# A change to a kernel

A Trainium2 kernel in raw Bass. Each change is traced through the code before it is run; then its result is given, and at the end why.

## The inputs

From the reference program:

~~~python
D_MODEL = 1024
BATCH = 1
SEQ = 512
DEPTH = 2
DEC_BATCH = 8
DEC_SEQ = 4
PAST_LEN = 256
PAGE_SIZE = 128
N_EVEN = (DEPTH + 1) // 2
N_ODD = DEPTH // 2
A_WIDTH = D_MODEL // 4
A_KERNEL = 3
DIL_GROUPS = ((128, 1), (512, 4), (2048, 16))
N_GROUPS_B = len(DIL_GROUPS)
HEADS_PER_GROUP = 4
HEAD_DIM = 64
B_QKV = N_GROUPS_B * HEADS_PER_GROUP * HEAD_DIM
B_OUT = HEADS_PER_GROUP * HEAD_DIM
IN_COLS = 3 * A_WIDTH + 3 * B_QKV
MIX_OUT = A_WIDTH + B_OUT
C_WIDTH = D_MODEL
C_KERNEL = 31
N_EXPERT_GROUPS = 4
EXPERTS_PER_GROUP = 8
N_EXPERTS = N_EXPERT_GROUPS * EXPERTS_PER_GROUP
TOP_K_IN_GROUP = 2
D_EXPERT = D_MODEL // 4
RMS_EPS = 1e-6
LN_EPS = 1e-5
NEG_INF = -1e30
kernel_name = "hybrid_shortconv_dilated_conformer_hmoe_step"
~~~

The reference program's inputs, by name, type and shape:

~~~text
x_prompt: float32 [1, 512, 1024]
x_sample: float32 [8, 4, 1024]
state_shortconv: float32 [1, 8, 2, 256]
cache_kv_w128: float32 [1, 8, 128, 2, 4, 64]
cache_kv_w512: float32 [1, 8, 256, 2, 4, 64]
cache_kv_w2048: float32 [1, 8, 256, 2, 4, 64]
state_conformer: float32 [1, 8, 30, 1024]
g_mix: float32 [2, 1024]
g_ffn: float32 [2, 1024]
g_final: float32 [1024]
w_in: float32 [1, 1024, 3072]
conv_a_w: float32 [1, 3, 256]
w_out: float32 [1, 512, 1024]
w_pw1: float32 [1, 1024, 2048]
b_pw1: float32 [1, 2048]
dw_w: float32 [1, 31, 1024]
dw_b: float32 [1, 1024]
ln_g: float32 [1, 1024]
ln_b: float32 [1, 1024]
w_pw2: float32 [1, 1024, 1024]
b_pw2: float32 [1, 1024]
w_router_group: float32 [2, 1024, 4]
b_router_group: float32 [2, 4]
w_router_expert: float32 [2, 1024, 32]
b_router_expert: float32 [2, 32]
w_gate: float32 [2, 32, 1024, 256]
w_up: float32 [2, 32, 1024, 256]
w_down: float32 [2, 32, 256, 1024]
~~~

## The kernel

This version passes the check below. Parts that the changes do not touch are left out, as marked.

~~~python
from contextlib import ExitStack
import concourse.bass as bass
import numpy as np
from concourse import mybir
F32 = mybir.dt.float32
BF16 = mybir.dt.bfloat16
I32 = mybir.dt.int32
ALU = mybir.AluOpType
ACT = mybir.ActivationFunctionType
AX = mybir.AxisListType
P = 128
D = 1024
KD = D // P
SEQ = 512
DEC_B, DEC_T = 8, 4
SAMPLES = DEC_B * DEC_T
TOK = SEQ + SAMPLES
TILES = 5
HALF = TOK // 2
ROWS = [P, P, P, P, SAMPLES]
# ... lines 21 to 24 left out
EXPERTS = 32
EGROUPS = 4
JOB = 64
ASSIGNED = 2 * TOK
MORE = (ASSIGNED - 1) // JOB
# ... lines 30 to 36 stand in the diff
PW1_SLOT = (2, 3, 0, 1)
PART_AT = (2, 5, 7)
DVE_TAPS = (((0, 1, 17),), ((0, 17, 31),), ((2, 1, 25),), ((2, 25, 31), (3, 1, 10)), ((3, 10, 25),),
            ((3, 25, 31), (5, 1, 19)), ((5, 19, 31),), ())
UP = SEQ + CK - 1
US = DEC_T + CK - 1
KEYS = [128, 256, 64]
KOFF = [0, 128, 384]
CACHED = 448
KV = 2 * CACHED + 4 * 256
# ... lines 47 to 56 stand in the diff
V_BP1, V_DWB, V_LNG, V_LNB, V_CA, V_DW = 48, 64, 72, 80, 88, 94
V_RB = V_DW + KD * CK
V_RW = V_RB + 72
V_END = V_RW + 2 * KD * 64
A_HT = 0
A_QK = A_HT + KD * TOK
A_V = A_QK + 12 * TOK
A_GB = A_V + TILES * 768
A_U = A_GB + 2 * TOK
A_YT = A_U + 2 * 514 + 2 * 48
# ... lines 67 to 88 left out
M_ROW = M_R + 2560
M_JOB = M_ROW + 10 * JOB
M_G = 2 * SLOT
# ... lines 92 to 98 left out
M_GF = 2 * SLOT - D
ARENA = max(B_ROW + D, A_YT + 4 * TOK, M_EXT + 512)
def program(nc, x_in, w_mix0, kv_in, w_out, w_pw1, w_pw2, w_moe, smalls, consts, masks, rows, st_a, st_c,
            y_out, k_out, v_out, ua_p_out, ua_s_out, uc_p_out, uc_s_out):
    ctx = ExitStack()
    with ctx:
        def sb(name, shape, dt=F32):
            return ctx.enter_context(nc.sbuf_tensor(name, shape, dt))
# ... lines 107 to 113 stand in the diff
        sv = sb("sv", [P, V_END])
        ar = sb("ar", [P, ARENA])
        stat = sb("stat", [P, 3, 8])
        vec = sb("vec", [P, 64])
        mb = sb("mb", [P, P + 1280], BF16)
# ... lines 119 to 127 stand in the diff
            a = ar[0:parts, off:off + n]
            return a.rearrange(pat, **dims) if pat else a
        ident = cst[:, C_ID:C_ID + P]
        mean_of = cst[:, C_MEAN:C_MEAN + P]
        def bcast(ap, shape):
            return ap.to_broadcast(shape)
# ... lines 134 to 137 left out
        smalls_in = sem("smalls_in")
        dense_w = [sem(f"dense_w{c}") for c in range(4)]
        later_w = [sem(f"later_w{c}") for c in range(3)]
        wout_w = sem("wout_w")
# ... lines 142 to 149 stand in the diff
        pool_link = sem("pool_link")
        stats_set = sem("stats_set")
        root_ready = sem("root_ready")
        inv_ready = sem("inv_ready")
        xn_ready = sem("xn_ready")
        turned = sem("turned")
# ... lines 156 to 207 left out
        class Moe:
            def __init__(self):
# ... lines 210 to 218 left out
                self.places = sem("places")
                self.table = sem("table")
                self.tokens = sem("tokens")
# ... lines 222 to 227 stand in the diff
                self.rows_kept = sem("rows_kept")
                self.w_in = [sem(f"w_in_{u}") for u in range(MSLOTS)]
                self.gu_done = sem("gu_done")
                self.sg_ready = sem("sg_ready")
                self.act_ready = sem("act_ready")
                self.at_done = sem("at_done")
                self.at_kept = sem("at_kept")
# ... lines 235 to 246 stand in the diff
                self.gu = sem(f"ex_gu{n}")
                self.sg = sem(f"ex_sg{n}")
                self.act = sem(f"ex_act{n}")
                self.at = sem(f"ex_at{n}")
                self.atk = sem(f"ex_atk{n}")
                self.down = sem(f"ex_down{n}")
                self.kept = sem(f"ex_kept{n}")
                self.out = sem(f"ex_out{n}")
        moe, ex = Moe(), [Further(0), Further(1)]
# ... lines 256 to 271 left out
        sigm = view(B_SIG, 2 * TOK, "p (h t) -> p h t", h=2)
        std = view(B_STD, TOK)
        brow = view(B_SIG, D)
        win = [view(o, SAMPLES * CK, "p (b i j) -> p b i j", b=DEC_B, i=DEC_T) for o in (B_WIN, B_ROW)]
        gfin = view(M_GF, D)
        xg = [view(M_G + D * v, D) for v in range(3)]
        xt = view(M_XT, D, "p (k t) -> p k t", k=KD)
        sg = view(M_SG, P)
# ... lines 280 to 294 stand in the diff
            body(0, True, MSLOTS)
            with eng.Fori(1, EXPERTS // MSLOTS) as it:
                body(it, False, MSLOTS)
            body(EXPERTS // MSLOTS, False, EXPERTS % MSLOTS)
        def later(first, u):
            return not first or u > 0
# ... lines 301 to 337 left out
        def _(sp):
            sp.dma_start(cst[:, :], consts).then_inc(consts_in, 16)
            sp.dma_start(sv[:, :], smalls).then_inc(smalls_in, 16)
            for i in range(3):
                sp.wait_ge(x_in_done[i], 16)
            sp.dma_start(ring[:, 0, :], w_mix0[0]).then_inc(dense_w[0], 16)
# ... lines 344 to 350 stand in the diff
                sp.wait_ge(proj_done, m)
                sp.dma_start(ring[:, c, 0:n], kv_in[c, :, 0:n]).then_inc(later_w[c], 16)
            sp.wait_ge(proj_done, 23)
            sp.dma_start(ring[:, 3, 0:4096], w_out).then_inc(wout_w, 16)
            def experts(n):
                for u in (2, 0, 1, 3) if n == 0 else (0, 1, 2, 3):
                    if n == 0:
                        if u < 3:
                            sp.wait_ge(so_done, 1)
                        else:
                            sp.wait_ge(wo_done, TILES)
                    elif u < 2:
                        sp.wait_ge(z_done, 2 * KD)
# ... lines 364 to 387 stand in the diff
            sp.dma_start(cs[:, :, :, :], st_c).then_inc(state_c_in, 16)
            for c in range(2):
                sp.wait_ge(z_done, 4 * (c + 1))
                sp.dma_start(ring[:, PW1_SLOT[c], 0:4096], w_pw2[c]).then_inc(later_w[c], 16)
            sp.wait_ge(u_ready, KD)
# ... lines 393 to 410 stand in the diff
            pool.wait_ge(proj_done, 17)
            nc.gpsimd.memset(ring[:, 2, R_QBD:R_QBD + 1536], 0.0).then_inc(pool_link, 1)
            pool.wait_ge(pool_link, 2)
            made = 0
            for g in range(GROUPS):
                for r in range(2):
                    for hh in range(2):
                        for bb in range(2):
                            src = qkT[64 * hh:64 * hh + 64, 2 * g + r, SEQ:TOK].rearrange(
# ... lines 420 to 423 left out
                            nc.gpsimd.tensor_copy(dst, src).then_inc(qbd_made, 1)
# ... lines 425 to 430 left out
            for n in range(16):
# ... lines 432 to 435 left out
                if n:
                    pool.wait_ge(qz_ready, n)
                nc.gpsimd.tensor_copy(
# ... lines 439 to 490 stand in the diff
            def make_diags(n):
                o = V_DW + CK * PE_CONV[n]
                nc.gpsimd.tensor_tensor(diags(n), bcast(fold[:, None, :], [P, CK, 32]),
                                        bcast(sv[:, o:o + CK][:, :, None], [P, CK, 32]), ALU.mult
# ... lines 495 to 509 left out
        def _(act):
            for i in range(TILES):
                act.dma_start(X[0:ROWS[i], i, :], x_in[P * i:P * i + ROWS[i], :]).then_inc(x_in_done[i], 16)
            links = [0]
            def link(ins):
                links[0] += 1
                ins.then_inc(act_link, 1)
                act.wait_ge(act_link, links[0])
            def norm(call):
                act.wait_ge(stats_set, 1)
                xn = xn_of(call)
                for s, i in tiles_of(call):
# ... lines 522 to 539 left out
                    if call % 2:
                        act.wait_ge(xn_ready, TILES * call + s + 1)
                        act.dma_start(xn_dram[P * i:P * i + r, :], xn[0:r, i, :]).then_inc(moe.xn_out, 16)
            norm(0)
            for m in range(23):
# ... lines 545 to 570 left out
                if m == 17:
# ... lines 572 to 574 left out
                    act.dma_start(v_out[SEQ:TOK, :], vS[0:SAMPLES, 4, :]).then_inc(outs_done, 16)
# ... lines 576 to 613 left out
            def experts(n):
                act.wait_ge(moe.routers, n + 1)
                nc.scalar.activation(view(M_R, TOK).rearrange("p (h t) -> p h t", h=2), psum[:, 0:2, 0:HALF],
                                     ACT.Copy).then_inc(moe.routers_kept, 1)
                act.wait_ge(moe.gshift, n + 1)
                g4 = view(M_R + 724, 20)
                nc.scalar.activation(g4, g4, ACT.Exp).then_inc(moe.gexp, 1)
# ... lines 621 to 646 stand in the diff
                                                min_val=0, max_val=MORE)
                    chunks = count(0)
                    with act.If(chunks > 0):
                        before = count(1)
# ... lines 651 to 664 stand in the diff
                def body(it, first, jobs):
                    for u in range(jobs):
                        silu(it, u, first)
                        if later(first, u):
                            finish(it, u - 1, first)
                over_experts(act, body)
                finish(EXPERTS // MSLOTS, EXPERTS % MSLOTS - 1, False)
# ... lines 672 to 681 stand in the diff
            experts(0)
            norm(2)
            def keep_sconv(c):
                act.wait_ge(sconv_summed, c + 1)
                out = cT[:, c, SEQ:TOK]
# ... lines 687 to 718 left out
            act.dma_start(brow, rows[0:1, :].to_broadcast([P, D])).then_inc(row_in, 16)
# ... lines 720 to 738 left out
        def _(dve):
            links = [0]
            def link(ins):
                links[0] += 1
                ins.then_inc(dve_link, 1)
                dve.wait_ge(dve_link, links[0])
# ... lines 745 to 751 left out
            def norm(call, update):
# ... lines 753 to 757 left out
                for s in range(TILES + 1):
# ... lines 759 to 767 left out
                    if s:
                        t = order[s - 1]
                        r = ROWS[t]
                        for h in range(2):
                            dve.wait_ge(turned, 10 * call + 2 * (s - 1) + h + 1)
                            g = sv[:, V_GAIN + 8 * call + 4 * h:V_GAIN + 8 * call + 4 * h + 4]
                            nc.vector.tensor_tensor(
                                hT[:, 4 * h:4 * h + 4, P * t:P * t + r],
                                psum[:, turn_bank(call, s - 1, h), :].rearrange("p (k t) -> p k t", k=4)[:, :, 0:r],
                                bcast(g[:, :, None], [P, 4, r]), ALU.mult).then_inc(hT_ready, 1)
            norm(0, lambda i: None)
            dve.wait_ge(masks_in, 16)
            nc.vector.tensor_copy(mb[:, 0:P], ident).then_inc(masks_made, 1)
            nc.vector.tensor_copy(mb[:, P:3 * P], view(A_YT, 2 * P)).then_inc(masks_made, 1)
            for g in (1, 2):
                src = view(A_YT + 2 * P * g, 2 * P)
                o = 3 * P + 4 * P * (g - 1)
                nc.vector.tensor_copy(mb[:, o:o + 3 * P].rearrange("p (j k) -> p j k", j=3),
                                      bcast(src[:, 0:P][:, None, :], [P, 3, P])).then_inc(masks_made, 1)
                nc.vector.tensor_copy(mb[:, o + 3 * P:o + 4 * P], src[:, P:2 * P]).then_inc(masks_made, 1)
            dve.wait_ge(masks_made, 6)
            for c in range(2):
# ... lines 790 to 792 left out
                if c == 0:
                    dve.wait_ge(state_a_in, 16)
                    dve.wait_ge(pool_link, 1)
                nc.vector.tensor_tensor(uP[:, c, 2:2 + HALF], psum[:, b, 0:HALF], aIn[:, c, 0:HALF],
                                        ALU.mult).then_inc(u_made, 1)
                nc.vector.tensor_tensor(uP[:, c, 2 + HALF:2 + SEQ], psum[:, b + 1, 0:SEQ - HALF],
                                        aIn[:, c, HALF:SEQ], ALU.mult).then_inc(u_made, 1)
                nc.vector.tensor_tensor(
                    uS[:, c, :, 2:6], psum[:, b + 1, SEQ - HALF:HALF].rearrange("p (b t) -> p b t", b=DEC_B),
                    aIn[:, c, SEQ:TOK].rearrange("p (b t) -> p b t", b=DEC_B), ALU.mult).then_inc(u_made, 1)
# ... lines 803 to 806 left out
            nc.vector.tensor_reduce(vec[:, 0:1], ps, AX.X, ALU.max, negate=True).then_inc(ss_max, 1)
            dve.wait_ge(ss_exp, 1)
            link(nc.vector.reciprocal(vec[:, 2:3], vec[:, 1:2]))
            nc.vector.tensor_scalar(ps, ps, vec[:, 2:3], None, ALU.mult).then_inc(ss_norm, 1)
# ... lines 811 to 814 left out
            for c in range(2):
# ... lines 816 to 825 left out
                nc.vector.tensor_tensor(yT[:, c, :], yT[:, c, :], gB[:, c, :], ALU.mult).then_inc(ya_made, 1)
            dve.wait_ge(so_turned, 1)
            for r in range(2):
                for hh in range(2):
                    for bb in range(2):
                        c = P * (2 * bb + r)
                        src = psum[64 * hh:64 * hh + 64, 0, c:c + P].rearrange("p (q c) -> p q c", q=4)
# ... lines 833 to 835 left out
                        nc.vector.tensor_copy(dst, src[:, :, o:o + 4]).then_inc(so_kept, 1)
# ... lines 837 to 840 left out
            def normalise(n):
# ... lines 842 to 844 left out
                nc.vector.tensor_scalar(sc, sc, vec[:, 8 + n % 2:9 + n % 2], None, ALU.mult).then_inc(p_ready, 1)
# ... lines 846 to 850 left out
            def add_from_psum(call, done):
                def update(i):
# ... lines 853 to 861 left out
                    dve.wait_ge(done, s + 1)
                    nc.vector.tensor_tensor(X[0:r, i, :], X[0:r, i, :],
                                            psum[0:r, b:b + 2, :].rearrange("p b c -> p (b c)"), ALU.add
                                            ).then_inc(x_updated, 1)
                return update
# ... lines 867 to 878 stand in the diff
                return update
            def experts(n):
                o = [M_R]
# ... lines 882 to 884 left out
                def const(c, k):
                    return cst[:, c:c + k]
# ... lines 887 to 907 left out
                row, job = vec[:, 50:60], stat.rearrange("p a b -> p (a b)")[:, 8:18]
# ... lines 909 to 963 left out
                def before(out, counts, incl):
# ... lines 965 to 981 left out
                R = view(M_ROW, 10 * JOB, "p (i r) -> p i r", i=10)
                C = view(M_JOB, 480, "p (i j) -> p i j", i=10)
                link(nc.vector.tensor_copy(ix[:, :, :], place))
                link(nc.vector.tensor_scalar(rowi, ix[:, :, :].rearrange("p i k -> p (i k)"), JOB - 1, None,
                                             ALU.bitwise_and))
                link(nc.vector.tensor_copy(row, rowi))
                tt_(job, flat, row, ALU.subtract)
                tt_(R, bcast(const(C_ROW, JOB)[:, None, :], [P, 10, JOB]), bcast(row[:, :, None], [P, 10, JOB]),
# ... lines 990 to 1003 stand in the diff
                        dve.wait_ge(moe.gu_done, 2 * pair + EXPERTS * n)
                    for h in range(2):
                        g = sv[:, V_GPK + 8 * n + 4 * h:V_GPK + 8 * n + 4 * h + 4]
                        nc.vector.tensor_tensor(
                            xt[:, 4 * h:4 * h + 4, :],
                            psum[:, 3 + 4 * h, :].rearrange("p (k t) -> p k t", k=4),
                            bcast(g[:, :, None], [P, 4, P]), ALU.mult).then_inc(moe.rows_kept, 1)
# ... lines 1011 to 1022 left out
                def further(it, u):
                    def count(what):
                        return dve.value_load(jt[0:1, bass.ds(MSLOTS * it + (EXPERTS * what + u), 1)],
                                                min_val=0, max_val=MORE)
                    chunks = count(0)
                    with dve.If(chunks > 0):
                        before = count(1)
                        with dve.Fori(0, chunks) as c:
                            dve.wait_ge(ex[n].turned, before + c + 2)
                            nc.vector.tensor_tensor(
                                xeT, psum[:, 7, :].rearrange("p (k t) -> p k t", k=KD),
                                bcast(sv[:, V_GPK + 8 * n:V_GPK + 8 * n + 8][:, :, None], [P, KD, JOB]), ALU.mult
                                ).then_inc(ex[n].turns_kept, 1)
                            dve.wait_ge(ex[n].sg, before + c + 1)
                            nc.vector.tensor_tensor(ave, sge, psum[:, 6, P:2 * P], ALU.mult).then_inc(ex[n].act, 1)
                            dve.wait_ge(ex[n].at, before + c + 1)
                            nc.vector.tensor_copy(aTe, psum[:, 7, 0:P]).then_inc(ex[n].atk, 1)
                def body(it, first, jobs):
                    for u in range(jobs):
                        if later(first, u):
                            keep_at(it, u - 1, first)
                        gate_up(it, u, first)
                        if u % 2 and jobs == MSLOTS:
                            keep_rows(3 * it + (u // 2 + 1))
                        if later(first, u):
                            further(it, u - 1)
# ... lines 1049 to 1054 left out
            norm(2, combine(0))
            def glu(c):
                b = 2
                ba = sv[:, V_BP1 + c:V_BP1 + c + 1]
# ... lines 1059 to 1065 stand in the diff
                                                    scalar=ba, in1=s[:, 0:HALF], op0=ALU.add, op1=ALU.mult))
                link(nc.vector.scalar_tensor_tensor(out=cu[:, c, CK - 1 + HALF:UP], in0=psum[:, b + 1, 0:SEQ - HALF],
                                                    scalar=ba, in1=s[:, HALF:SEQ], op0=ALU.add, op1=ALU.mult))
                nc.vector.scalar_tensor_tensor(
                    out=cs[:, c, :, CK - 1:US], in1=s[:, SEQ:TOK].rearrange("p (b t) -> p b t", b=DEC_B),
                    in0=psum[:, b + 1, SEQ - HALF:HALF].rearrange("p (b t) -> p b t", b=DEC_B),
                    scalar=ba, op0=ALU.add, op1=ALU.mult).then_inc(u_ready, 1)
            def conv(c, lo, hi):
# ... lines 1074 to 1077 left out
                for j in range(lo, hi):
                    w = sv[:, V_DW + CK * c + j:V_DW + CK * c + j + 1]
                    src = cu[:, c, j:j + SEQ]
# ... lines 1081 to 1086 left out
            def sample_sums(c):
                dve.wait_ge(sconv_made, c + 1)
                nc.vector.tensor_reduce(cT[:, c, SEQ:TOK].rearrange("p (b t) -> p b t", b=DEC_B), win[c % 2],
                                        AX.X, ALU.add).then_inc(sconv_summed, 1)
# ... lines 1091 to 1104 left out
            for k in range(KD):
                nc.vector.tensor_tensor(cT[:, k, :], cT[:, k, :], std, ALU.mult).then_inc(scaled, 1)
# ... lines 1107 to 1113 left out
            for i in range(TILES):
# ... lines 1115 to 1119 left out
                nc.vector.scalar_tensor_tensor(out=view(D * i, D, parts=r), in0=X[0:r, i, :],
                                               scalar=stat[0:r, 2, i:i + 1], in1=gfin[0:r, :],
                                               op0=ALU.mult, op1=ALU.mult).then_inc(y_ready, 1)
        @block.tensor
        def _(pe):
            mm, tr = nc.tensor.matmul, nc.tensor.transpose
            pe.wait_ge(consts_in, 16)
            def turn(call, s):
# ... lines 1128 to 1130 left out
                for h in range(2):
# ... lines 1132 to 1137 left out
                    t.then_inc(turned, 1)
# ... lines 1139 to 1167 left out
            for m in range(23):
# ... lines 1169 to 1171 left out
                chunk = 0 if m < 6 else 1 if m < 12 else 2 if m < 17 else 3
                if m in (0, 6, 12, 17):
                    pe.wait_ge(dense_w[chunk], 16)
# ... lines 1175 to 1221 left out
            def scores(n):
# ... lines 1223 to 1231 left out
                at = 0
# ... lines 1233 to 1273 left out
            def project(call, src, blocks, weights, done):
                for s, i in tiles_of(call):
# ... lines 1276 to 1290 left out
                    t.then_inc(done, 1)
# ... lines 1292 to 1300 left out
            def experts(n):
# ... lines 1302 to 1316 left out
                mk = view(M_R + TOK + 180 + 40 + 4 * 160, 160)
                mm(psum[:, 5, 0:160], mean_of, mk, start=True, stop=True)
                mm(psum[:, 6, 0:160], cst[:, C_TRI:C_TRI + P], mk, start=True, stop=True).then_inc(moe.ranks, 1)
                stay_warm(12)
                pe.wait_ge(moe.places, n + 1)
                R = view(M_ROW, 10 * JOB, "p (i r) -> p i r", i=10)
                C = view(M_JOB, 480, "p (i j) -> p i j", i=10)
# ... lines 1324 to 1331 stand in the diff
                pe.wait_ge(moe.jobs, n + 1)
                def turn_rows(it, v, first=False):
                    pe.wait_ge(moe.rows_in[v % 3], 16 * it + 16 * (n * len(range(v % 3, 16, 3)) + v // 3 + 1))
                    if not first:
                        pe.wait_ge(moe.rows_kept, MSLOTS * it + (2 * v + 32 * n))
                    rows_ = xg[v % 3].rearrange("t (d k) -> t k d", k=KD)
# ... lines 1338 to 1341 left out
                def gate_up(it, u, first):
                    pe.wait_ge(moe.w_in[u], 16 * it + (16 * loads_before(n, u) + 16))
# ... lines 1344 to 1356 left out
                def further(it, u, last):
                    def count(what):
                        return pe.value_load(jt[0:1, bass.ds(MSLOTS * it + (EXPERTS * what + u), 1)],
                                                min_val=0, max_val=MORE)
                    chunks = count(0)
                    w = slot(u % MSLOTS)[:, 0:4096].rearrange("p (k f c) -> p k f c", k=KD, f=2)
                    with pe.If(chunks > 0):
                        before = count(1)
                        with pe.Fori(0, chunks) as c:
                            pe.wait_ge(moe.rows_kept, MSLOTS * it + (EXPERTS * n + 2 * min(u // 2 + 2, last)))
                            pe.wait_ge(ex[n].rows, 16 * (before + c) + 16)
                            pe.sem_inc(moe.seen, 1)
# ... lines 1369 to 1371 left out
                            t.then_inc(ex[n].turned, 1)
                            pe.wait_ge(ex[n].kept, before + c + 1)
                            pe.wait_ge(ex[n].turns_kept, before + c + 1)
# ... lines 1375 to 1378 left out
                            t.then_inc(ex[n].gu, 1)
                            pe.wait_ge(ex[n].act, before + c + 1)
                            tr(psum[:, 7, 0:P], ave, ident).then_inc(ex[n].at, 1)
                            pe.wait_ge(ex[n].atk, before + c + 1)
# ... lines 1383 to 1387 left out
                            t.then_inc(ex[n].down, 1)
# ... lines 1389 to 1393 left out
                def down(it, u, first):
                    pe.wait_ge(moe.at_kept, MSLOTS * it + (EXPERTS * n + u + 1))
                    if not first or u >= 2:
                        pe.wait_ge(moe.y_kept, MSLOTS * it + (EXPERTS * n + u - 1))
# ... lines 1398 to 1403 left out
                def body(it, first, jobs):
                    for u in range(jobs):
                        gate_up(it, u, first)
                        if u % 2 and jobs == MSLOTS:
                            turn_rows(it, u // 2 + 1)
                        if later(first, u):
                            further(it, u - 1, 4 if jobs == MSLOTS else 1)
                            down(it, u - 1, first)
                pe.sem_inc(ex[n].turned, 1)
                turn_rows(0, 0, True)
                over_experts(pe, body)
                last = EXPERTS // MSLOTS, EXPERTS % MSLOTS - 1
# ... lines 1416 to 1450 left out
            for m in range(2 * KD):
                c, gate = m // 2, m % 2 == 0
                b = 2 * (m % 2)
                if m % 4 == 0:
                    pe.wait_ge(dense_w[m // 4], 32)
# ... lines 1456 to 1491 left out
def constants():
# ... lines 1493 to 1504 left out
    new = np.arange(32)
    for g in range(3):
        mine = (new[None] // 4) == b[:, None]
        ok[:, CACHED + 32 * g:CACHED + 32 * g + 32] = mine & (
# ... lines 1509 to 1521 stand in the diff
def prompt_masks():
    p = np.arange(P)
    q, k = p[:, None], p[None, :]
# ... lines 1525 to 1528 left out
    return np.concatenate([np.where(o, 0, NEG) for o in ok], 1).astype(np.float32)
# ... lines 1530 to 1532 left out
def kernel(**inputs):
# ... lines 1534 to 1536 left out
    cat, con = np.concatenate, np.ascontiguousarray
    arrays = {}
# ... lines 1539 to 1558 left out
    arrays["w_pw1"] = np.stack([blocks_of(cat([w[:, 256 * c:256 * c + 256], w[:, D + 256 * c:D + 256 * c + 256]], 1))
                                for c in range(4)])
    arrays["w_pw2"] = np.stack([blocks_of(con(a["w_pw2"][0][:, 512 * c:512 * c + 512])) for c in range(2)])
    moe = np.empty((2, EXPERTS, P, SLOT), np.float32)
    gu = moe[..., 0:4096].reshape(2, EXPERTS, P, KD, 2, 2, P)
    gu[:, :, :, :, :, 0] = a["w_gate"].reshape(2, EXPERTS, P, KD, 2, P)
# ... lines 1565 to 1571 stand in the diff
        return np.broadcast_to(v.reshape(1, -1), (P, v.size))
    router = [cat([a["w_router_group"][n], a["w_router_expert"][n], np.zeros((D, 28), np.float32)], 1)
              for n in range(2)]
    arrays["smalls"] = con(cat(
        [col(a["g_mix"][0]), col(a["g_ffn"][0]), col(a["g_mix"][1]), col(a["g_ffn"][1]),
         a["g_ffn"][0].reshape(P, KD), a["g_ffn"][1].reshape(P, KD), col(a["b_pw1"][0]), col(a["dw_b"][0]),
# ... lines 1578 to 1605 left out
~~~

## The check

Each version is built for the chip and then run in the instruction-level simulator with its race detector on. The run must end, and the outputs must be finite and agree with the reference within bounds. A version can fail by a data race, a semaphore race, a deadlock, NaN or inf, wrong values, a read of memory that it has not written, or a refusal by the build. The simulator fills memory that was never written with NaN and refuses most reads of bytes that still belong to an earlier tile. The race detector takes semaphore waits and drains, with what follows from them, as order. Queue order serves between TensorE's matmuls and transposes, except in the row-tile case below; on another engine it does not order a compute instruction's write after an earlier compute instruction's read, whatever the distance. It also counts as data races, when nothing orders them, two engines on one PSUM bank and 32-partition quadrant, reads included; two matmuls from different row tiles of one tiling mode into one bank and quadrant; and two Pool instructions in which different Q7 cores both read or both write the same 16 partitions, the cores being counted from each operand's start partition. A wait on an engine's compute instruction covers its earlier compute instructions. Most reads of SBUF or PSUM bytes last written under another tensor's name are refused, padding included.

## Change 1, to the kernel above

~~~diff
--- before.py
+++ after.py
@@ -30,7 +30,6 @@
 SLOT = 6144
 SLOTS = 4
 MSLOTS = SLOTS + 2
-PIECE = 1024
 CK = 31
 PE_CONV = (1, 4, 6, 7)
 DVE_CONV = tuple(c for c in range(KD) if c not in PE_CONV)
@@ -47,10 +46,11 @@
 C_ID, C_TRI, C_MEAN = 0, 128, 256
 C_SM = 384
 C_SMALL = C_SM + CACHED + 3 * SAMPLES
-(C_IOTAP, C_E64, C_THR, C_VALID, C_SEL) = (
-    C_SMALL, C_SMALL + 32, C_SMALL + 64, C_SMALL + 72, C_SMALL + 77)
-C_ROW, C_JOB, C_TOKEN = C_SEL + 36, C_SEL + 100, C_SEL + 148
-C_END = C_TOKEN + TILES
+C_IOTAP, C_THR, C_VALID, C_SEL = C_SMALL, C_SMALL + 32, C_SMALL + 40, C_SMALL + 45
+C_ROW, C_JOB, C_CODE, C_HALF = C_SEL + 36, C_SEL + 100, C_SEL + 148, C_SEL + 158
+C_E64, C_END = C_JOB, C_HALF + 1
+JOBS = EXPERTS + MORE
+SKIP = 4096
 C_FOLD = C_SM + 512
 V_GAIN = 0
 V_GPK = 32
@@ -107,7 +107,8 @@
         def sem(name):
             return ctx.enter_context(nc.semaphore(name))
         xn_dram = nc.dram_tensor("normed_rows", (TOK, D), F32, kind="Internal").ap()
-        ys_dram = nc.dram_tensor("expert_outputs", ((EXPERTS + MORE) * JOB, D), F32, kind="Internal").ap()
+        ys_dram = nc.dram_tensor("expert_outputs", (4 * TOK, 512), F32, kind="Internal").ap()
+        spare_dram = nc.dram_tensor("spare_rows", (JOB, 32), F32, kind="Internal").ap()
         ring = sb("ring", [P, SLOTS, SLOT])
         X = sb("X", [P, TILES, D])
         cst = sb("cst", [P, C_END])
@@ -119,9 +120,11 @@
         eps = sb("eps", [P, 2])
         cw = sb("cw", [P, TILES, 2])
         ix = sb("ix", [P, TILES, 2], I32)
-        tb = sb("tb", [P, 2 * MORE], I32)
+        tb = sb("tb", [P, JOBS], I32)
         ixg = sb("ixg", [P, 3], I32)
         ixe = sb("ixe", [P, 1], I32)
+        ixy = sb("ixy", [P, 4], I32)
+        tg = mb[:, 0:4 * MORE].bitcast(I32)
         jt = sb("jt", [1, 2 * EXPERTS], I32)
         psum = ctx.enter_context(nc.psum_tensor("psum", [P, 8, 512], F32))
         def view(off, n, pat=None, parts=P, **dims):
@@ -142,8 +145,6 @@
         state_a_in = sem("state_a_in")
         state_c_in = sem("state_c_in")
         row_in = sem("row_in")
-        zeros_made = sem("zeros_made")
-        zeros_out = sem("zeros_out")
         outs_done = sem("outs_done")
         dve_link = sem("dve_link")
         act_link = sem("act_link")
@@ -222,6 +223,8 @@
                 self.jobs = sem("jobs")
                 self.xn_out = sem("xn_out")
                 self.ix_ready = sem("ix_ready")
+                self.iy_ready = sem("iy_ready")
+                self.rows_clear = sem("rows_clear")
                 self.seen = sem("seen")
                 self.rows_in = [sem(f"rows_in_{v}") for v in range(3)]
                 self.rows_turned = sem("rows_turned")
@@ -235,12 +238,13 @@
                 self.down_done = sem("down_done")
                 self.y_kept = sem("y_kept")
                 self.y_out = [sem(f"y_out_{b}") for b in range(3)]
-                self.gathered = [sem(f"gathered_{q}") for q in range(2 * TILES)]
+                self.fetched = [sem(f"fetched_{i}") for i in range(TILES)]
                 self.all_out = sem("all_out")
                 self.combined = sem("combined")
         class Further:
             def __init__(self, n):
                 self.ix = sem(f"ex_ix{n}")
+                self.iy = sem(f"ex_iy{n}")
                 self.rows = sem(f"ex_rows{n}")
                 self.turned = sem(f"ex_turned{n}")
                 self.turns_kept = sem(f"ex_turns_kept{n}")
@@ -280,15 +284,13 @@
         av = [view(M_ACT + P * b, P) for b in range(2)]
         aT = view(M_AT, P)
         yj = [view(M_Y + 512 * b, 512) for b in range(3)]
-        yg = [ring[:, q // 2, 4096 + D * (q % 2):4096 + D * (q % 2) + D] for q in range(8)] + [xg[0], xg[1]]
+        yg = [ring[:, i, 4096:4096 + 2 * D] for i in range(4)] + [view(M_G, 2 * D)]
         xe = view(M_EX, D, parts=JOB)
         xeT = view(M_EXT, 512, "p (k t) -> p k t", k=KD)
         ye = cst[:, C_SM:C_SM + 512]
         sge, ave, aTe = (view(M_EXT + P * b, P) for b in range(3))
         def slot(u):
             return ring[:, u, :] if u < SLOTS else view(M_W + SLOT * (u - SLOTS), SLOT)
-        def pieces(u):
-            return slot(u).rearrange("p (c x) -> p c x", x=PIECE)
         def loads_before(n, u):
             return n * len(range(u, EXPERTS, MSLOTS))
         def over_experts(eng, body):
@@ -344,7 +346,6 @@
             sp.dma_start(view(A_YT, 6 * P), masks).then_inc(masks_in, 16)
             sp.dma_start(ring[:, 1, :], w_mix0[1]).then_inc(dense_w[1], 16)
             sp.dma_start(ring[:, 2, :], w_mix0[2]).then_inc(dense_w[2], 16)
-            sp.wait_ge(zeros_out, 16 * 8)
             sp.dma_start(ring[:, 3, :], w_mix0[3]).then_inc(dense_w[3], 16)
             for c, m in enumerate((6, 12, 17)):
                 n = KV * (3 if c < 2 else 2)
@@ -364,24 +365,32 @@
                         sp.wait_ge(part_done, len(PE_CONV))
                     else:
                         sp.wait_ge(pw2_done, TILES)
-                    sp.dma_start(pieces(u), w_moe[n, u].rearrange("c p x -> p c x")).then_inc(moe.w_in[u], 16)
+                    sp.dma_start(ring[:, u, :], w_moe[n, u]).then_inc(moe.w_in[u], 16)
                 sp.wait_ge(moe.xn_out, 16 * TILES * (n + 1))
                 sp.wait_ge(moe.routers, n + 1)
                 for u in range(SLOTS, MSLOTS):
-                    sp.dma_start(pieces(u), w_moe[n, u].rearrange("c p x -> p c x")).then_inc(moe.w_in[u], 16)
+                    sp.dma_start(slot(u), w_moe[n, u]).then_inc(moe.w_in[u], 16)
                 def weights(it, jobs):
                     for u in range(jobs):
                         sp.wait_ge(moe.down_done, MSLOTS * it + (EXPERTS * n + u + 1 - MSLOTS))
                         sp.sem_inc(moe.seen, 1)
                         b = (u - 2) % MSLOTS
                         sp.wait_ge(moe.w_in[b], 16 * it + 16 * (loads_before(n, b) + (u >= 2)))
-                        sp.dma_start(pieces(u), w_moe[n, bass.ds(MSLOTS * it + u, 1), :, :, :].rearrange(
-                            "a c p x -> p (a c) x")).then_inc(moe.w_in[u], 16)
+                        sp.dma_start(slot(u), w_moe[n, bass.ds(MSLOTS * it + u, 1), :, :].rearrange(
+                            "a p c -> (a p) c")).then_inc(moe.w_in[u], 16)
                 with sp.Fori(1, EXPERTS // MSLOTS) as it:
                     weights(it, MSLOTS)
                 weights(EXPERTS // MSLOTS, EXPERTS % MSLOTS)
+            def fetch(n):
+                sp.wait_ge(moe.all_out, n + 1)
+                for i in range(TILES):
+                    src = ys_dram.rearrange("(t q) c -> t (q c)", q=4)[P * i:P * i + ROWS[i], :]
+                    sp.dma_start(yg[i][0:ROWS[i], :], src).then_inc(moe.fetched[i], 16)
             experts(0)
             for c in range(4):
+                if c == 2:
+                    fetch(0)
+                    sp.wait_ge(moe.fetched[TILES - 2], 16)
                 sp.wait_ge(moe.down_done, EXPERTS - MSLOTS + (PW1_SLOT[c] - EXPERTS) % MSLOTS + 1)
                 sp.dma_start(ring[:, PW1_SLOT[c], 0:4096], w_pw1[c]).then_inc(dense_w[c], 16)
             sp.wait_ge(hT_ready, 30)
@@ -393,18 +402,13 @@
             sp.dma_start(uc_p_out, cu[:, :, SEQ:UP]).then_inc(outs_done, 16)
             sp.dma_start(uc_s_out, cs[:, :, :, :]).then_inc(outs_done, 16)
             experts(1)
+            fetch(1)
             for i in range(TILES):
                 sp.wait_ge(y_ready, i + 1)
                 sp.dma_start(y_out[P * i:P * i + ROWS[i], :], view(D * i, D, parts=ROWS[i])).then_inc(outs_done, 16)
             sp.wait_ge(outs_done, 16 * (TILES + 7))
         @block.gpsimd
         def _(pool):
-            nc.gpsimd.memset(ring[:, 3, 0:D], 0.0).then_inc(zeros_made, 1)
-            pool.wait_ge(zeros_made, 1)
-            pool.wait_ge(dense_w[1], 16)
-            for t in range(8):
-                o = EXPERTS * JOB + P * t
-                pool.dma_start(ys_dram[o:o + P, :], ring[:, 3, 0:D]).then_inc(zeros_out, 16)
             nc.gpsimd.memset(uP[:, :, 0:2], 0.0).then_inc(pool_link, 1)
             pool.dma_start(uS[:, :, :, 0:2], st_a).then_inc(state_a_in, 16)
             pool.wait_ge(proj_kept, 6)
@@ -439,52 +443,84 @@
                     qz[hh][64 * hh:64 * hh + 64, :, :],
                     qkT[64 * hh:64 * hh + 64, h // 2:6:2, P * i:P * i + P]).then_inc(qz_ready, 1)
             def experts(n):
-                pool.wait_ge(moe.tokens, n + 1)
+                pool.dma_start(spare_dram, cst[0:JOB, C_FOLD:C_FOLD + 32]).then_inc(ex[n].out, 16)
+                pool.wait_ge(moe.places, n + 1)
+                nc.gpsimd.memset(xg[0], 0.0).then_inc(moe.rows_clear, 1)
                 pool.wait_ge(moe.jobs, n + 1)
+                nc.gpsimd.memset(xg[1], 0.0).then_inc(moe.rows_clear, 1)
+                pool.wait_ge(moe.tokens, 3 * n + 3)
+                nc.gpsimd.memset(xg[2], 0.0).then_inc(moe.rows_clear, 1)
                 pool.wait_ge(moe.xn_out, 16 * TILES * (n + 1))
-                def rows_of(pair, v, first=False):
+                def rows_of(pair, u, first=False):
+                    v = (u // 2) % 3
                     if not first:
                         pool.wait_ge(moe.rows_turned, pair + (16 * n - 2))
-                    nc.gpsimd.tensor_copy(ixg[:, v:v + 1], tb[:, bass.ds(pair, 1)]).then_inc(moe.ix_ready, 1)
+                    else:
+                        pool.wait_ge(moe.rows_clear, 3 * n + v + 1)
+                    nc.gpsimd.tensor_copy(ixg[:, v:v + 1], tg[:, bass.ds(pair, 1)]).then_inc(moe.ix_ready, 1)
                     pool.wait_ge(moe.ix_ready, pair + (16 * n + 1))
                     pool.sem_inc(moe.seen, 1)
-                    pool.indirect_dma_start(xg[v], None, xn_dram, bass.IndirectOffsetOnAxis(ixg[:, v:v + 1], 0)
-                                            ).then_inc(moe.rows_in[v], 16)
-                def further_rows(it, u):
-                    def count(what):
-                        return pool.value_load(jt[0:1, bass.ds(MSLOTS * it + (EXPERTS * what + u), 1)],
-                                                min_val=0, max_val=MORE)
-                    chunks = count(0)
+                    pool.indirect_dma_start(xg[v], None, xn_dram, bass.IndirectOffsetOnAxis(ixg[:, v:v + 1], 0),
+                                            bounds_check=TOK - 1, oob_is_err=False).then_inc(moe.rows_in[v], 16)
+                def counts(it, u):
+                    return (pool.value_load(jt[0:1, bass.ds(MSLOTS * it + (EXPERTS * what + u), 1)],
+                                            min_val=0, max_val=MORE) for what in range(2))
+                def chunk_rows(chunk):
+                    pool.wait_ge(ex[n].turned, chunk + 1)
+                    o = nc.s_assert_within(chunk + MORE, MORE, 2 * MORE - 1,
+                                           skip_runtime_bounds_check_because="at most MORE chunks")
+                    nc.gpsimd.tensor_copy(ixe[0:JOB, 0:1], tg[0:JOB, bass.ds(o, 1)]).then_inc(ex[n].ix, 1)
+                    pool.wait_ge(ex[n].ix, chunk + 1)
+                    pool.sem_inc(moe.seen, 1)
+                    pool.indirect_dma_start(xe, None, xn_dram, bass.IndirectOffsetOnAxis(ixe[0:JOB, 0:1], 0),
+                                            bounds_check=TOK - 1, oob_is_err=False).then_inc(ex[n].rows, 16)
+                def chunk_out(chunk):
+                    pool.wait_ge(ex[n].kept, chunk + 2)
+                    o = nc.s_assert_within(chunk + EXPERTS, EXPERTS, JOBS - 1,
+                                           skip_runtime_bounds_check_because="at most MORE chunks")
+                    nc.gpsimd.tensor_copy(ixy[:, 3:4], tb[:, bass.ds(o, 1)]).then_inc(ex[n].iy, 1)
+                    pool.wait_ge(ex[n].iy, chunk + 1)
+                    pool.sem_inc(moe.seen, 1)
+                    pool.indirect_dma_start(ys_dram, bass.IndirectOffsetOnAxis(ixy[:, 3:4], 0), ye, None,
+                                            bounds_check=4 * TOK - 1, oob_is_err=False).then_inc(ex[n].out, 16)
+                def further_first(it, u):
+                    chunks, before = counts(it, u)
                     with pool.If(chunks > 0):
-                        before = count(1)
-                        with pool.Fori(0, chunks) as c:
-                            pool.wait_ge(ex[n].turned, before + c + 1)
-                            o = nc.s_assert_within(before + c + MORE, MORE, 2 * MORE - 1,
-                                                   skip_runtime_bounds_check_because="at most MORE chunks")
-                            nc.gpsimd.tensor_copy(ixe[0:JOB, 0:1], tb[0:JOB, bass.ds(o, 1)]).then_inc(ex[n].ix, 1)
-                            pool.wait_ge(ex[n].ix, before + c + 1)
-                            pool.sem_inc(moe.seen, 1)
-                            pool.indirect_dma_start(xe, None, xn_dram, bass.IndirectOffsetOnAxis(ixe[0:JOB, 0:1], 0)
-                                                    ).then_inc(ex[n].rows, 16)
-                def body(it, gathers):
-                    for v in range(MSLOTS // 2):
-                        if v < gathers:
-                            rows_of(3 * it + (v + 3), v)
-                        further_rows(it, 2 * v + 2)
-                        further_rows(it, 2 * v + 3)
+                        chunk_rows(before)
+                def further_rest(it, u):
+                    chunks, before = counts(it, u)
+                    with pool.If(chunks > 0):
+                        with pool.If(chunks > 1):
+                            with pool.Fori(1, chunks) as c:
+                                chunk_rows(before + c)
+                                chunk_out(before + c - 1)
+                        chunk_out(before + chunks - 1)
+                def outputs(it, u):
+                    b = u % 3
+                    pool.wait_ge(moe.y_kept, MSLOTS * it + (EXPERTS * n + u + 1))
+                    nc.gpsimd.tensor_copy(ixy[:, b:b + 1], tb[:, bass.ds(MSLOTS * it + u, 1)]).then_inc(moe.iy_ready, 1)
+                    pool.wait_ge(moe.iy_ready, MSLOTS * it + (EXPERTS * n + u + 1))
+                    pool.sem_inc(moe.seen, 1)
+                    pool.indirect_dma_start(ys_dram, bass.IndirectOffsetOnAxis(ixy[:, b:b + 1], 0), yj[b], None,
+                                            bounds_check=4 * TOK - 1, oob_is_err=False).then_inc(moe.y_out[b], 16)
+                def body(it, gathers, jobs=MSLOTS, last=False):
+                    for u in range(jobs):
+                        if u % 2 == 0 and gathers:
+                            rows_of(3 * it + (u // 2 + 4), u + 8)
+                        further_rest(it, u)
+                        if not (last and u == jobs - 1):
+                            further_first(it, u + 1)
+                        outputs(it, u)
                 for v in range(3):
-                    rows_of(v, v, True)
-                further_rows(0, 0)
-                further_rows(0, 1)
+                    rows_of(v, 2 * v, True)
+                nc.gpsimd.memset(xe, 0.0).then_inc(pool_link, 1)
+                pool.wait_ge(pool_link, 3 + 2 * n)
+                further_first(0, 0)
+                rows_of(3, 6)
                 with pool.Fori(0, 4) as it:
-                    body(it, 3)
-                body(4, 1)
-                pool.wait_ge(moe.all_out, n + 1)
-                for q in range(2 * TILES):
-                    i, k = q // 2, q % 2
-                    pool.indirect_dma_start(
-                        yg[q][0:ROWS[i], :], None, ys_dram,
-                        bass.IndirectOffsetOnAxis(ix[0:ROWS[i], i, k:k + 1], 0)).then_inc(moe.gathered[q], 16)
+                    body(it, True)
+                body(4, False)
+                body(5, False, EXPERTS % MSLOTS, True)
             experts(0)
             pool.wait_ge(hT_ready, 30)
             nc.gpsimd.memset(cu[:, :, 0:CK - 1], 0.0).then_inc(pool_link, 1)
@@ -621,26 +657,18 @@
                 act.wait_ge(moe.eshift, n + 1)
                 nc.scalar.activation(vec[:, 30:35], vec[:, 25:30], ACT.Exp).then_inc(moe.eexp, 1)
                 act.sem_inc(ex[n].kept, 1)
-                act.sem_inc(ex[n].out, 1)
                 act.wait_ge(moe.jobs, n + 1)
                 def silu(it, u, first):
                     act.wait_ge(moe.gu_done, MSLOTS * it + (EXPERTS * n + u + 1))
                     if not first or u:
                         act.wait_ge(moe.act_ready, MSLOTS * it + (EXPERTS * n + u))
                     nc.scalar.activation(sg, psum[:, u % 2, 0:P], ACT.Silu).then_inc(moe.sg_ready, 1)
-                def store(job, y, done):
-                    rows = ys_dram.rearrange("(j r) c -> j r c", r=JOB)[bass.ds(job, 1), :, :].rearrange(
-                        "a r c -> (a r) c")
-                    for q in range(2):
-                        act.dma_start(rows[:, 512 * q:512 * q + 512], y[64 * q:64 * q + 64, :]).then_inc(done, 16)
                 def keep_y(it, u, first):
                     b = u % 3
                     act.wait_ge(moe.down_done, MSLOTS * it + (EXPERTS * n + u + 1))
                     if not first or u >= 3:
-                        act.wait_ge(moe.y_out[b], 64 * it + 32 * (n * len(range(b, EXPERTS, 3)) + u // 3))
+                        act.wait_ge(moe.y_out[b], 32 * it + 16 * (n * len(range(b, EXPERTS, 3)) + u // 3))
                     nc.scalar.activation(yj[b], psum[:, 4 + u % 2, :], ACT.Copy).then_inc(moe.y_kept, 1)
-                    act.wait_ge(moe.y_kept, MSLOTS * it + (EXPERTS * n + u + 1))
-                    store(MSLOTS * it + u, yj[b], moe.y_out[b])
                 def further(it, u):
                     def count(what):
                         return act.value_load(jt[0:1, bass.ds(MSLOTS * it + (EXPERTS * what + u), 1)],
@@ -651,14 +679,10 @@
                         with act.Fori(0, chunks) as c:
                             act.wait_ge(ex[n].gu, before + c + 1)
                             nc.scalar.activation(sge, psum[:, 6, 0:P], ACT.Silu).then_inc(ex[n].sg, 1)
-                            act.wait_ge(ex[n].out, 32 * (before + c) + 1)
+                            act.wait_ge(ex[n].out, 16 * (before + c) + 16)
                             act.sem_inc(moe.seen, 1)
                             act.wait_ge(ex[n].down, before + c + 1)
                             nc.scalar.activation(ye, psum[:, 6, :], ACT.Copy).then_inc(ex[n].kept, 1)
-                            act.wait_ge(ex[n].kept, before + c + 2)
-                            job = nc.s_assert_within(before + c + EXPERTS, EXPERTS, EXPERTS + MORE - 1,
-                                                     skip_runtime_bounds_check_because="at most MORE chunks")
-                            store(job, ye, ex[n].out)
                 def finish(it, u, first):
                     further(it, u)
                     keep_y(it, u, first)
@@ -672,10 +696,10 @@
                 if n == 1:
                     act.dma_start(gfin, rows[1:2, :].to_broadcast([P, D])).then_inc(row_in, 16)
                 for b in range(3):
-                    act.wait_ge(moe.y_out[b], 32 * (n + 1) * len(range(b, EXPERTS, 3)))
+                    act.wait_ge(moe.y_out[b], 16 * (n + 1) * len(range(b, EXPERTS, 3)))
                 further_chunks, before_last = (act.value_load(jt[0:1, o:o + 1], min_val=0, max_val=MORE)
                                                for o in (EXPERTS - 1, 2 * EXPERTS - 1))
-                act.wait_ge(ex[n].out, 32 * (before_last + further_chunks) + 1)
+                act.wait_ge(ex[n].out, 16 * (before_last + further_chunks) + 16)
                 act.sem_inc(moe.all_out, 1)
             act.wait_ge(outs_done, 16 * 5)
             norm(1)
@@ -867,12 +891,11 @@
             def combine(n):
                 def update(i):
                     r = ROWS[i]
+                    dve.wait_ge(moe.fetched[i], 16 * (n + 1))
                     for k in range(2):
-                        q = 2 * i + k
-                        dve.wait_ge(moe.gathered[q], 16 * (n + 1))
                         if k:
                             dve.wait_ge(moe.combined, TILES * n + i + 1)
-                        nc.vector.scalar_tensor_tensor(out=X[0:r, i, :], in0=yg[q][0:r, :],
+                        nc.vector.scalar_tensor_tensor(out=X[0:r, i, :], in0=yg[i][0:r, D * k:D * k + D],
                                                        scalar=cw[0:r, i, k:k + 1], in1=X[0:r, i, :],
                                                        op0=ALU.mult, op1=ALU.add
                                                        ).then_inc(x_updated if k else moe.combined, 1)
@@ -990,14 +1013,18 @@
                     ALU.is_equal)
                 tt_(C, bcast(const(C_JOB, 48)[:, None, :], [P, 10, 48]), bcast(job[:, :, None], [P, 10, 48]),
                     ALU.is_equal)
-                byt = view(M_JOB, 480, "p (i j) -> p i j", i=TILES)
-                nc.vector.tensor_tensor(byt, byt, bcast(const(C_TOKEN, TILES)[:, :, None], [P, TILES, 96]), ALU.mult
+                nc.vector.tensor_tensor(C, C, bcast(const(C_CODE, 10)[:, :, None], [P, 10, 48]), ALU.mult
                                         ).then_inc(moe.places, 1)
                 link(nc.vector.tensor_copy(jt[0:1, 0:EXPERTS], extra[0:1, :]))
                 nc.vector.tensor_copy(jt[0:1, EXPERTS:2 * EXPERTS], xb[0:1, :]).then_inc(moe.jobs, 1)
                 dve.wait_ge(moe.table, n + 1)
-                link(nc.vector.tensor_copy(tb[:, 0:MORE], psum[:, 7, 0:MORE]))
-                nc.vector.tensor_copy(tb[0:JOB, MORE:2 * MORE], psum[0:JOB, 7, MORE:2 * MORE]).then_inc(moe.tokens, 1)
+                link(nc.vector.tensor_scalar(tb[:, :], psum[:, 7, 0:JOBS], 2.0, const(C_HALF, 1), ALU.mult, ALU.add))
+                for e in range(2):
+                    mine = slice(64 * e, 64 * e + 64)
+                    nc.vector.tensor_scalar(tg[mine, 0:MORE], tb[mine, e:EXPERTS:2], 2, None,
+                                            ALU.arith_shift_right).then_inc(moe.tokens, 1)
+                nc.vector.tensor_scalar(tg[0:JOB, MORE:2 * MORE], tb[0:JOB, EXPERTS:JOBS], 2, None,
+                                        ALU.arith_shift_right).then_inc(moe.tokens, 1)
                 def keep_rows(pair, first=False):
                     dve.wait_ge(moe.rows_turned, pair + (16 * n + 1))
                     if not first:
@@ -1059,7 +1086,7 @@
                 dve.wait_ge(z_done, 2 * c + 2)
                 dve.wait_ge(sig_ready, c + 1)
                 if c == 0:
-                    dve.wait_ge(pool_link, 3)
+                    dve.wait_ge(pool_link, 4)
                     dve.wait_ge(state_c_in, 16)
                 s = sigm[:, c % 2, :]
                 link(nc.vector.scalar_tensor_tensor(out=cu[:, c, CK - 1:CK - 1 + HALF], in0=psum[:, b, 0:HALF],
@@ -1324,8 +1351,7 @@
                 for i in range(10):
                     r = ROWS[i // 2]
                     for h in range(2):
-                        w = MORE if h else 2 * MORE
-                        t = mm(psum[64 * h:64 * h + 64, 7, 0:w], R[0:r, i, :], C[0:r, i, 32 * h:32 * h + w],
+                        t = mm(psum[64 * h:64 * h + 64, 7, 0:JOBS], R[0:r, i, :], C[0:r, i, :],
                                start=i == 0, stop=i == 9)
                 t.then_inc(moe.table, 1)
                 stay_warm(7)
@@ -1509,13 +1535,14 @@
             (new[None] % 4 <= i[:, None]) if g == 0 else (new[None] % 4 == i[:, None]))
     c[:, C_SM:C_SM + 544] = np.where(ok, 0, neg)
     c[:, C_IOTAP:C_IOTAP + 32] = np.arange(32) + 100
-    c[:, C_E64:C_E64 + 32] = 64 * np.arange(32)
     c[:, C_THR:C_THR + 8] = 64 * np.arange(1, 9)
     c[:, C_VALID:C_VALID + 5] = 1
     c[SAMPLES:, C_VALID + 4] = 0
     c[:, C_ROW:C_ROW + JOB] = np.arange(JOB)
-    c[:, C_JOB:C_JOB + 48] = JOB * np.concatenate([np.arange(0, 32, 2), np.arange(32, 48), np.arange(1, 32, 2)])
-    c[:, C_TOKEN:C_TOKEN + TILES] = p[:, None] + P * np.arange(TILES)
+    c[:, C_JOB:C_JOB + JOBS] = JOB * np.arange(JOBS)
+    for i in range(10):
+        c[:, C_CODE + i] = 2 * (p + P * (i // 2)) + i % 2 - SKIP
+    c[:, C_HALF] = 2 * SKIP + p // JOB
     for h in range(2):
         c[64 * h:64 * h + 36, C_SEL:C_SEL + 36] = np.eye(36)
     return c
@@ -1565,7 +1592,7 @@
     gu[:, :, :, :, :, 1] = a["w_up"].reshape(2, EXPERTS, P, KD, 2, P)
     moe[..., 0:4096] = gu.reshape(2, EXPERTS, P, 4096)
     moe[..., 4096:] = a["w_down"].reshape(2, EXPERTS, 2, P, D).transpose(0, 1, 3, 2, 4).reshape(2, EXPERTS, P, 2 * D)
-    arrays["w_moe"] = con(moe.reshape(2, EXPERTS, P, SLOT // PIECE, PIECE).transpose(0, 1, 3, 2, 4))
+    arrays["w_moe"] = moe
     def col(v):
         return v.reshape(-1, P).T
     def spread(v):
~~~

### Trace

1. Hunks in order.
 - Constants: `PIECE` and `C_TOKEN` go. `C_CODE`, `C_HALF`, `JOBS`, `SKIP` come, and `C_E64` aliases `C_JOB`.
 - DRAM: `ys_dram` becomes (4*TOK, 512); `spare_dram` is new.
 - SBUF: `tb` is [P, JOBS], `ixy` is new, `tg` is an int32 view of `mb`.
 - Semaphores: `zeros_*` and `gathered` go; `iy_ready`, `rows_clear`, `fetched`, `ex.iy` come.
 - `yg` becomes five 2D-wide views; `pieces` goes.
 - SP: plain weight loads, `fetch(n)`, no zeros wait.
 - Pool: no zeroing; clears of `xg` and `xe`, bounded gathers, split further chunks, scatters of outputs.
 - ACT: stores go, counts of `y_out` and `ex.out` halve.
 - DVE: `combine`, the coded job table, `tg`, `pool_link` 4.
 - PE: table matmuls of width JOBS in bank 7.
 - Host: constants and the `w_moe` layout.

2. Constant layout. TOK = 544, ASSIGNED = 1088, MORE = 1087//64 = 16, JOBS = 48. Offsets from C_SMALL: IOTAP 0–32, THR 32–40, VALID 40–45, SEL 45–81, ROW 81–145, JOB 145–193, CODE 193–203, HALF 203. C_END is 204, where it was 230. The first 32 entries of `JOB * np.arange(JOBS)` are 64*arange(32), which is what `C_E64` held. Nothing overlaps, and, without padding, SBUF shrinks slightly.

3. Does the code decode properly? `C_CODE` gives 2t + k − 4096. One-hot products leave that value, or 0 for an empty row. Then `2.0` and `C_HALF` give 4t + 2k + h, or 8192 + h when empty. All are small integers, exact in fp32. In bounds means at most 2175 = `4 * TOK - 1`; 8192 is skipped. `tg` is that shifted right by 2: t, or 2048, which exceeds `TOK - 1` = 543. The rearrangement `"(t q) c -> t (q c)"` puts k = 0 in columns 0–1023 and k = 1 in 1024–2047, matching `D * k:D * k + D`. Half h of `yj` is partitions 64h on, as the removed store had it. The mapping is right.

4. Are the operands legal? The first `tensor_scalar` has one PSUM input and an SBUF [P, 1] scalar, fp32. The shifts read and write int32 within the same partitions. The Trainium skill's vector-operand page describes arithmetic right shifts and unconverted scalars in raw-bit mode. `tg` spans 64 bf16 = 32 int32 = 2*MORE columns, 4-byte aligned. Job columns `e:EXPERTS:2` number 16. Partitions 64–127 of columns 16–31 are never read as indices. Closed.

5. `mb` aliasing: PE may read masks in attention. DVE writes `tg` only after `dve.wait_ge(moe.table, n + 1)`, an increment on a later PE instruction, so attention reads are done. Users of `mb` after `experts(0)` are not printed; the printed later code names none.

6. Bank 7: both halves write 48 columns in separate quadrants, each with its own `start=i == 0`. DVE reads after `moe.table`. The next row transposes need `rows_in`, which follows `pool.wait_ge(moe.tokens, 3 * n + 3)`, after the linked read. Three increments per layer equal 3n+3.

7. Do the `xg` memsets hit live scratch? `xg[0]` follows `places`, `xg[1]` `jobs`, `xg[2]` `tokens`. M_R's value is left out. If M_R = M_G, `xg[0]` covers offsets 0–1023, logits and `g4` among them. `extra` and `xb`, read after `places`, are formed after `ranks`, whose input `mk` sits at 1404–1563; their exact addresses are not printed. `xg[2]` would cover the start of R at 2560, and `tokens` follows PE's read of R. The printed staging fits that overlap. The gather follows `rows_clear` 3n+v+1, on increments of one engine.

8. `pool_link`: `uP` 1, `ring` 2, `xe` 3, `cu` 4, `xe` again 5. Waits are 3 + 2n = 3 and 5, and DVE's 4. These agree.

9. Row gathers: pairs 0, 1, 2, then 3 by `rows_of(3, 6)` with v = 0. In the loop `3 * it + (u // 2 + 4)` gives 4, 5, 6 with v = 1, 2, 0; it = 3 gives 13, 14, 15. Sixteen pairs, `pair % 3` always. Rows skipped by bounds keep zeros or older finite rows, so nothing unwritten is read.

10. Can Pool block PE? At it = 0, u = 0, `rows_of(4)` needs pair 1 turned. PE does that at u = 1 before `further(0)`, with rows already gathered. `outputs(0)` then needs `y_kept` 1, hence `further(0)` and `down(0)`; `further_first(0)` and `further_rest(0)` came earlier. At u = 2, `rows_of(5)` needs pair 2, turned by PE at u = 3 before `further(2)`; PE first needs `further(1)`, whose Pool part ended at u = 1. At u = 4, `rows_of(6)` needs pair 3, turned at u = 5 after `further(3)`, already served. At it = 1, u = 0, pair 4 is turned after `further(5)`, served too. The tail, `body(5, False, 2, True)`, does experts 30 and 31 and starts no 32nd. No cycle.

11. Further chunks, three of them: Pool issues rows 0; then rows 1, out 0, rows 2, out 1, and last out 2. Rows 1 wait for `turned` 2, out 0 for `kept` 2. ACT at chunk 1 waits `ex.out` 32: spare 16 plus out 0's 16, which Pool issues without needing chunk 1's down. With one chunk, `chunks > 1` is false and only out 0 runs. The spare DMA finishes (`ex.out` 16) before ACT writes `ye`, so no two increments mix on that semaphore.

12. The spare source `C_FOLD` is in `cst`. Pool has passed `proj_done`, hence `consts_in`. Who rewrites fold, and when, is left out; a writer after `hT_ready` 30 is ordered through `all_out`, which follows ACT's wait on `ex[n].out`.

13. Output buffers: per trip each b gets two DMAs, so 32 per `it`. u = 3 waits 16, u = 5 waits 16. Totals are 11, 11, 10. `ixy[:, b]` is rewritten only after `y_kept`, which follows ACT's wait for the DMA three jobs back. `ixy[:, 3:4]` is guarded by `kept` the same way.

14. Scatters on `ys_dram` with different b run unordered. Indices 4t + 2k + h are unique over all jobs, so no two write the same row. That an access tracker uses actual rows is not shown; the bytes are disjoint.

15. `fetch`: `all_out` follows every `y_out` and the last `ex.out`, so all 2176 rows are written and landed. The destinations, ring columns 4096–6143 and M_G, were last read by down matmuls and row transposes, finished by then. The pw1 loads touch columns 0–4095. SP's wait on `fetched[3]` depends on its own DMAs only, so it cannot block.

16. Removed zeroing: the slot 3 load had waited on `zeros_out` because the zeroing DMAs read `ring[:, 3, 0:D]`. No printed line still waits on `zeros_*` or `gathered`. The weight array is (2, 32, 128, 6144), and `w_moe[n, u]` is [128, 6144] like `slot(u)`; the dynamic form folds a size-1 axis.

17. Weighing: no printed line yields a fault. The riskiest new access is the scatter into `ys_dram` followed by the plain read in `fetch`, closed by `sp.wait_ge(moe.all_out, n + 1)` after ACT's waits on `moe.y_out[b]` and `ex[n].out`. The residual doubts are the unseen scratch addresses under `xg[0]`, the fold writer, and how unordered scatters are tracked; a data race would be the likeliest failure. The forecast is a pass.

Verdict before the run: it passes the check (chance of passing: 77 in 100).

### Result

The version passed the check. It also gave the right result on a Trainium2 chip.

## Why change 1 passed

A near version was refused by the build:

~~~text
AssertionError: ran out of SBUF while allocating tensor jt (dt.int32[1, 64]); need 256B, have 144B (base=229200, top=229344)
  line 1619, in kernel: program(nc, *args)
  line 127, in program: jt = sb("jt", [1, 2 * EXPERTS], I32)
  line 107, in sb: return ctx.enter_context(nc.sbuf_tensor(name, shape, dt))
~~~

From that version to this one (the hunks that bear on the fault; 8 others are left out):

~~~diff
--- before.py
+++ after.py
@@ -47,8 +47,7 @@
 C_SM = 384
 C_SMALL = C_SM + CACHED + 3 * SAMPLES
-(C_IOTAP, C_E64, C_THR, C_VALID, C_SEL) = (
-    C_SMALL, C_SMALL + 32, C_SMALL + 64, C_SMALL + 72, C_SMALL + 77)
+C_IOTAP, C_THR, C_VALID, C_SEL = C_SMALL, C_SMALL + 32, C_SMALL + 40, C_SMALL + 45
 C_ROW, C_JOB, C_CODE, C_HALF = C_SEL + 36, C_SEL + 100, C_SEL + 148, C_SEL + 158
-C_END = C_HALF + 1
+C_E64, C_END = C_JOB, C_HALF + 1
 JOBS = EXPERTS + MORE
 SKIP = 4096
@@ -125,4 +125,5 @@
         ixe = sb("ixe", [P, 1], I32)
         ixy = sb("ixy", [P, 4], I32)
+        tg = mb[:, 0:4 * MORE].bitcast(I32)
         jt = sb("jt", [1, 2 * EXPERTS], I32)
         psum = ctx.enter_context(nc.psum_tensor("psum", [P, 8, 512], F32))
@@ -1533,5 +1536,4 @@
     c[:, C_SM:C_SM + 544] = np.where(ok, 0, neg)
     c[:, C_IOTAP:C_IOTAP + 32] = np.arange(32) + 100
-    c[:, C_E64:C_E64 + 32] = 64 * np.arange(32)
     c[:, C_THR:C_THR + 8] = 64 * np.arange(1, 9)
     c[:, C_VALID:C_VALID + 5] = 1
~~~

SBUF space was the tight place. The builder's message says `jt` needed 256 B with 144 B left, 112 B short. The deciding rule, that every tensor must fit the remaining space, comes from the message.

The line that gives the space is `C_E64, C_END = C_JOB, C_HALF + 1`. Counted from `C_SMALL`, the near version's `C_END` is 236 and this one's is 204: 32 fp32 columns of `cst`, 128 B per partition. Then 144 + 128 = 272 B are free where 256 B are needed, if the left-out hunks change no other tensor's size; the hunks shown change none.

`tg = mb[:, 0:4 * MORE].bitcast(I32)` adds a view and no bytes; on that count, 32 int32 columns of their own would take 128 B and leave too little for `jt` (not run).

The alias keeps the values right because `c[:, C_JOB:C_JOB + JOBS] = JOB * np.arange(JOBS)` begins with 64 times 0 to 31, exactly what the dropped `C_E64` row held. Bytes under `tg` are written after `dve.wait_ge(moe.table, n + 1)`; they held the first 64 columns of the bf16 identity in `mb[:, 0:P]`, and later readers of these are not in the printed lines.

On data movement, `all_out` follows ACT's waits on `y_out` and `ex[n].out`, so `fetch` reads landed rows. The near version stopped at the build and tested none of that.

The trace in hindsight. The forecast was right. Step 2 decided the space question: it found `C_END` at 204 and showed that the aliased entries equal the old ones. Recounted: without padding, `cst` loses 104 B against the starting kernel while `tb` gains 64 B and `ixy` 16 B, a net 24 B less, which agrees with "SBUF shrinks slightly" for unpadded sizes. Taken with the 272 B above, that would have left the starting kernel 248 B for `jt`, too few for a kernel that built, so padding or a left-out hunk also enters the count. The trace did not add this in bytes or see how little was spare. Step 7 only supposed M_R = M_G; steps 5 and 12 rested on left-out users of `mb` and the fold. The pass settles these for the simulator run, and step 14's doubt about unordered scatters too; the chip run shows the right result.

To carry over. When a change adds index tables and constants to a kernel whose SBUF is nearly full, add up each tensor's bytes per partition, and check that any constant overlaid to save space holds the same values.
